# A change to a kernel

A Trainium2 kernel in Tile. Each change is traced through the code before it is run; then its result is given, and at the end why.

## The inputs

From the reference program:

~~~python
D_MODEL = 1024
BATCH = 1
SEQ = 1024
DEPTH = 1
D_MIX = D_MODEL
HEAD_DIM = 64
D_ATTN = D_MIX // 2
N_Q_HEADS = D_ATTN // HEAD_DIM
N_KV_HEADS = 2
Q_PER_KV = N_Q_HEADS // N_KV_HEADS
WINDOW = 128
BLOCK = WINDOW
D_SSM = D_MIX - D_ATTN
SSM_GROUP = 16
N_SSM_GROUPS = D_SSM // SSM_GROUP
STATE = 64
D_KV = N_KV_HEADS * HEAD_DIM
D_IN = D_ATTN + 2 * D_KV + D_SSM
D_FF = ((8 * D_MODEL // 3 + 127) // 128) * 128
N_MOD = 9
EPS = 1e-6
kernel_name = "hybrid_swa_sinks_s5_macaron_sandwich_adaln"
~~~

The reference program's inputs, by name, type and shape:

~~~text
x: float32 [1, 1024, 1024]
c: float32 [1, 1024]
w_ada: float32 [1, 1024, 9216]
b_ada: float32 [1, 9216]
g_pre_ff1: float32 [1, 1024]
g_post_ff1: float32 [1, 1024]
w1_gate: float32 [1, 1024, 2816]
w1_up: float32 [1, 1024, 2816]
w1_down: float32 [1, 2816, 1024]
g_pre_mix: float32 [1, 1024]
g_post_mix: float32 [1, 1024]
w_in: float32 [1, 1024, 1280]
attn_sinks: float32 [1, 8]
ssm_a_re: float32 [1, 32, 64]
ssm_a_im: float32 [1, 32, 64]
ssm_log_step: float32 [1, 32]
ssm_b_re: float32 [1, 32, 64, 16]
ssm_b_im: float32 [1, 32, 64, 16]
ssm_c_re: float32 [1, 32, 16, 64]
ssm_c_im: float32 [1, 32, 16, 64]
ssm_d: float32 [1, 512]
ssm_w_glu: float32 [1, 512, 512]
ssm_b_glu: float32 [1, 512]
g_attn_out: float32 [1, 512]
g_ssm_out: float32 [1, 512]
w_out: float32 [1, 1024, 1024]
g_pre_ff2: float32 [1, 1024]
g_post_ff2: float32 [1, 1024]
w2_gate: float32 [1, 1024, 2816]
w2_up: float32 [1, 1024, 2816]
w2_down: float32 [1, 2816, 1024]
~~~

## The kernel

This version passes the check below. Parts that the changes do not touch are left out, as marked.

~~~python
from contextlib import ExitStack
import numpy as np
import concourse.bass as bass
import concourse.tile as tile
from concourse import mybir
from concourse.masks import make_identity
from concourse._compat import with_exitstack
F32 = mybir.dt.float32
F32R = mybir.dt.float32r
I32 = mybir.dt.int32
AF = mybir.ActivationFunctionType
ALU = mybir.AluOpType
MUL, ADD, SUB, MAX, MIN = ALU.mult, ALU.add, ALU.subtract, ALU.max, ALU.min
P = 128
D = 1024
NK = 8
NT = 8
FF = 2816
NF = FF // P
EPS = 1e-6
NH = 8
BIG = 12582912.0
NEG = -1.0e30
@with_exitstack
def tile_layer(ctx: ExitStack, tc: tile.TileContext, a: dict, out: bass.AP, stage: str = "all"):
    nc = tc.nc
    pe, act, dve, pool, sp = nc.tensor, nc.scalar, nc.vector, nc.gpsimd, nc.sync
    cp = ctx.enter_context(tc.tile_pool(name="consts", bufs=1))
    sb = ctx.enter_context(tc.tile_pool(name="slots", bufs=1))
    sm = ctx.enter_context(tc.tile_pool(name="small", bufs=4))
    ps = ctx.enter_context(tc.tile_pool(name="banks", bufs=1, space=bass.MemoryType.PSUM))
    dr = ctx.enter_context(tc.tile_pool(name="dram", bufs=1, space=bass.MemoryType.DRAM))
    uid = [0]
    def slot(tag, shape, dt=F32):
        uid[0] += 1
        return sb.tile([P] + list(shape), dt, tag=tag, name=f"{tag}_{uid[0]}")
    def bank(tag, shape=(512,)):
        uid[0] += 1
        return ps.tile([P] + list(shape), F32, tag=tag, name=f"{tag}_{uid[0]}")
    def small(n, name):
        uid[0] += 1
        return sm.tile([P, n], F32, tag=f"s_{name}_{n}", name=f"s{uid[0]}")
    class Rot:
        def __init__(self, *tags):
            self.tags, self.i = tags, 0
        def __call__(self):
            t = self.tags[self.i % len(self.tags)]
            self.i += 1
            return t
    def names(c, *idx):
        return tuple(f"{c}{i}" for i in idx)
    def split(hi, lo, src, eng=dve):
        act.copy(hi, src)
        eng.tensor_tensor(lo, src, hi.bitcast(F32), op=SUB)
    def mm3(psum, wh, wl, xh, xl, first, last, goes_on=False):
        pe.matmul(psum, wh, xh, start=first, stop=False, skip_group_check=goes_on)
        pe.matmul(psum, wh, xl, start=False, stop=False, skip_group_check=goes_on)
        pe.matmul(psum, wl, xh, start=False, stop=last, skip_group_check=goes_on)
    last_of = {}
    def pinned(f, *args):
        traced = nc.cur_bb.bb.instructions
        n = len(traced)
        r = f(*args)
        for i in list(traced[n:]):
            prev = last_of.get(i.engine)
            if prev is not None:
                tc.add_manual_dep(
                    i, prev.name, mybir.DependencyInfo(mybir.DependencyClass.NoSync, mybir.DependencyReason.DATA),
                    reason="pinned",
                )
            last_of[i.engine] = i
        return r
    tr_rot = Rot("b6", "b7")
    o_rot = Rot(*names("h", *range(8)))
    ident = cp.tile([P, P], F32, name="ident")
    make_identity(nc, ident)
    ones = cp.tile([P, 2], F32, name="ones")
    pool.memset(ones, 1.0)
    cols = cp.tile([P, 136], F32, name="cols")
    modc = cp.tile([P, 72], F32, name="modc")
    gsc = cp.tile([P, 3, 8], F32, name="gsc")
    ggc = cp.tile([P, 3, 8], F32, name="ggc")
    r8 = cp.tile([P, 16], F32, name="r8")
    rstd_a, rstd_s, ss_a = (cp.tile([P, 8], F32, name=x) for x in ("rstd_a", "rstd_s", "ss_a"))
    sink = cp.tile([P, NH], F32, name="sink")
    rows = cp.tile([8, 3, P], F32, name="rows")
    def load_c(eng):
        crow = slot("c0", [D])
        eng.dma_start(crow, a["c"].partition_broadcast(P))
        act.activation(crow, crow, AF.Silu)
        return crow
    crow = load_c(sp)
    sp.dma_start(cols, a["cols"])
    b_ada = cols[:, 0:72]
    gains = cols[:, 72:120].rearrange("p (v k) -> p v k", v=6)
    g_attn, g_ssm, b_glu, d_col = (cols[:, 120 + 4 * i : 124 + 4 * i] for i in range(4))
    x_d = [a["x"], dr.tile([NT, P, D], F32, name="x1_d"), dr.tile([NT, P, D], F32, name="x2_d"), out]
    row_d = dr.tile([3, D], F32, name="row_d")
    e_d = dr.tile([4, P, 4, 2, P], F32, name="e_d")
    f_d = dr.tile([4, P, 2, 4, P], F32, name="f_d")
    tw_d = dr.tile([4, P, 2, 512], F32, name="tw_d")
    kp_d = dr.tile([512, 240], F32, name="kp_d")
    g_ds = [dr.tile([NF // 2, 7, P, 512], F32, name=f"g_d{i}") for i in range(2)]
    def rsqrt(v, n):
        s, y = small(n, "rss"), small(n, "rsy")
        act.activation(s, v, AF.Sqrt)
        dve.reciprocal(y, s)
        dve.scalar_tensor_tensor(s, y, -0.5, y, op0=MUL, op1=MUL)
        dve.tensor_tensor(s, s, v, op=MUL)
        dve.scalar_tensor_tensor(y, s, 1.5, y, op0=ADD, op1=MUL)
        return y
    def rstd_of(ss, n, count):
        v = small(n, "rsv")
        dve.tensor_scalar(v, ss, 1.0 / count, EPS, op0=MUL, op1=ADD)
        return rsqrt(v, n)
    def row_rstd(src, junk):
        ss = small(1, "ss")
        act.activation(junk, src, AF.Square, accum_out=ss)
        return rstd_of(ss, 1, D)
    def ada_load(j, tag):
        w = slot(tag, [D])
        pool.dma_start(w, a["w_ada"][j])
        return w
    def ada_block(j, w, crow=crow):
        return dve.tensor_tensor_reduce(w, w, crow, 1.0, b_ada[:, j : j + 1], MUL, ADD, modc[:, j : j + 1])
    def ada_half(j, h, w, crow):
        start = (modc if h else b_ada)[:, j : j + 1]
        dve.tensor_tensor_reduce(w, w, crow[:, 512 * h : 512 * h + 512], 1.0, start, MUL, ADD, modc[:, j : j + 1])
    def mod(v):
        return modc[:, 8 * v : 8 * v + 8]
    def gate_row(n, v, half):
        g = ggc[:, n, :]
        if half:
            dve.scalar_tensor_tensor(g, mod(v), 0.5, gains[:, 2 * n + 1, :], op0=MUL, op1=MUL)
        else:
            dve.tensor_tensor(g, mod(v), gains[:, 2 * n + 1, :], op=MUL)
    def gate_store(n):
        pt = bank(tr_rot(), [P])
        pe.transpose(pt[0:8, :], ggc[:, n, :], ident)
        act.copy(rows[:, n, :], pt[0:8, :])
        pool.dma_start(row_d[n].rearrange("(k p) -> k p", p=P), rows[:, n, :])
    def scale_cols(n, v, ks=slice(0, 8)):
        dve.scalar_tensor_tensor(gsc[:, n, ks], mod(v)[:, ks], 1.0, gains[:, 2 * n, ks], op0=ADD, op1=MUL)
    def load_row(n, tag):
        r = slot(tag, [D])
        sp.dma_start(r, row_d[n].partition_broadcast(P))
        return r
    def turned(xs, b, scale=None):
        pt = bank(tr_rot(), [4, P])
        for kk in range(4):
            k = 4 * b + kk
            xk = xs[:, k * P : (k + 1) * P]
            if scale is None:
                pe.transpose(pt[:, kk, :], xk, ident)
            else:
                pe.matmul(pt[:, kk, :], xk, scale, start=True, stop=True)
        return pt
# ... lines 158 to 175 left out
    def by_j(x, c, n):
        return x.rearrange("p (j c) -> p j c", j=8)[:, :, c : c + n]
    def to_mix(t, xs, stage, b, i):
        pt = turned(xs, b)
        for kk in range(4):
            k = 4 * b + kk
            dst, src = by_j(stage[k], 16 * i, 16), pt[:, kk, :].rearrange("p (j l) -> p j l", j=8)
            scale, shift = gsc[:, 1, k : k + 1], mod(3)[:, k : k + 1]
            if b == 0:
                act.activation(dst, src, AF.Identity, scale=scale, bias=shift)
            else:
                dve.tensor_scalar(dst, src, scale, shift, op0=MUL, op1=ADD)
    def split_mix(ts, stage, hm, ks):
        for k in ks:
            split(*(by_j(x[k], 16 * ts[0], 16 * len(ts)) for x in hm), by_j(stage[k], 0, 16 * len(ts)))
    def epilogue(n, t, f, grow, x_tag, j_tag, g_tag, normed, eng=dve):
        xt, junk, g = slot(x_tag, [D]), slot(j_tag, [D]), slot(g_tag, [D])
        sp.dma_start(xt, x_d[n][t])
        r = row_rstd(f, junk)
        eng.tensor_tensor(g, f, grow, op=MUL)
        dve.scalar_tensor_tensor(xt, g, r[:, 0:1], xt, op0=MUL, op1=ADD)
        sp.dma_start(x_d[n + 1][t], xt)
        if normed:
            r = row_rstd(xt, f)
            act.activation(f, xt, AF.Identity, scale=r[:, 0:1])
# ... lines 201 to 225 left out
    class Weights:
        ORDER = ("1", "5", "6", "2", "7", "3", "4")
        def __init__(self, w, first_tags, eng):
            self.w, self.first_tags, self.eng = w, first_tags, eng
            self.seq = [(u, m) for u in range(2, NF) for m in self.ORDER]
            self.raw, self.state, self.ops, self.n = {}, {}, {}, 0
            self.src, self.summed = {}, set()
            self.r_rot = Rot(*names("r", 0, 1, 2, 3))
            self.w_rot = Rot(*names("w", 0, 1, 2, 3))
            self.t_rot = Rot("t0", "t1")
        def load(self, u, c):
            if u >= NF or (u, c) in self.raw:
                return
            r = slot(self.r_rot(), [2, 512])
            sp.dma_start(r, self.w[u // 2, u % 2, c])
            self.raw[u, c] = r
            self.state.setdefault(u, {})
        def first(self, c):
            for u in range(2):
                self.load(u, c)
                for f in range(2):
                    op = slot(self.w_rot() if c == 0 else self.first_tags[2 * u + f], [2, 512], F32R)
                    split(op[:, 0], op[:, 1], self.raw[u, c][:, f], self.eng if c == 0 else dve)
                    self.ops[u, f, c] = op
# ... lines 250 to 268 left out
        def conv(self, upto):
            while self.n < min(upto, len(self.seq)):
                u, m = self.seq[self.n]
                self.sum(self.n)
                op = slot(self.w_rot(), [2, 512], F32R)
                split(op[:, 0], op[:, 1], self.src.pop(self.n))
                self.ops[u, m] = op
                self.n += 1
                if m == "4":
                    for i in range(2):
                        self.load(u + 2, i)
                self.sum(self.n)
    A_OF = {"1": "a11", "2": "a12", "3": "s4", "4": "a22", "5": "s1", "6": "s2", "7": "s3"}
    class GateUp:
        def __init__(self, n, wt, hf, slots, eng):
            self.g_d, self.wt, self.hf, self.slots, self.eng = g_ds[n // 2], wt, hf, slots, eng
            self.pb_rot = Rot(*names("b", 0, 1, 2, 3, 4, 5))
            self.A, self.pb, self.st = {}, {}, {}
        def q(self, r, c, k):
            return self.hf[4 * c + k][:, 512 * r : 512 * r + 512]
        def put(self, name, k, src):
            o = slot(self.slots[name][k], [2, 512], F32R)
            split(o[:, 0], o[:, 1], src, self.eng if name == "a12" and k % 2 else dve)
            self.A.setdefault(name, []).append(o)
        def block(self, r, c, k):
            self.put(f"a{r + 1}{c + 1}", k, self.q(r, c, k))
        def s12(self):
            q = self.q
            for k in range(4):
                dve.tensor_tensor(q(1, 1, k), q(1, 0, k), q(1, 1, k), op=ADD)
                self.put("s1", k, q(1, 1, k))
                dve.tensor_tensor(q(1, 0, k), q(0, 0, k), q(1, 0, k), op=SUB)
            for k in range(4):
                dve.tensor_tensor(q(1, 1, k), q(1, 1, k), q(0, 0, k), op=SUB)
                self.put("s2", k, q(1, 1, k))
                dve.tensor_tensor(q(0, 1, k), q(0, 1, k), q(1, 1, k), op=SUB)
        def s34(self):
            for k in range(4):
                self.put("s3", k, self.q(1, 0, k))
            for k in range(4):
                self.put("s4", k, self.q(0, 1, k))
        def first(self, r, c, between=None):
            for k in range(4):
                x = self.A[f"a{r + 1}{c + 1}"][k]
                for u in range(2):
                    for f in range(2):
                        if c == 0 and k == 0:
                            self.pb[r, u, f] = bank(f"b{4 * r + 2 * u + f}")
                        w = self.wt.ops[u, f, c][:, :, k * P : (k + 1) * P]
                        mm3(self.pb[r, u, f], w[:, 0], w[:, 1], x[:, 0], x[:, 1], c == 0 and k == 0, c == 1 and k == 3)
                if between:
                    between(k)
        def first_done(self, r):
            for f in range(2):
                s = slot(o_rot(), [512])
                act.activation(s, self.pb[r, 0, f], AF.Silu)
                dve.tensor_tensor(s, s, self.pb[r, 1, f], op=MUL)
                self.result(0, r, f, s)
            if r == 1:
                with tc.high_priority():
                    self.sums(0, [slot(o_rot(), [512]) for _ in range(4)])
        def result(self, pair, r, f, s):
            self.st[r, f] = s
            if (r, f) != (1, 0):
                sp.dma_start(self.g_d[pair, {(0, 0): 0, (0, 1): 1, (1, 1): 3}[r, f]], s)
        def sums(self, pair, dst):
            a11, a12, a21, a22 = (self.st[i] for i in ((0, 0), (0, 1), (1, 0), (1, 1)))
            s1, s2, s3, s4 = dst
            for m, d, x, y, op in ((7, s3, a11, a21, SUB), (5, s1, a21, a22, ADD), (6, s2, s1, a11, SUB), (3, s4, a12, s2, SUB)):
                self.eng.tensor_tensor(d, x, y, op=op)
                sp.dma_start(self.g_d[pair, m - 1], d)
        def rest(self, hook, pin):
            U = {}
            wt = self.wt
            CHAIN = {"1": 0, "6": 0, "7": 0, "4": 0, "5": 1, "3": 1, "2": 2}
            def step(u, m):
                op, x = wt.ops.pop((u, m)), self.A[A_OF[m]]
                st = U.setdefault(u, {})
                opens = m in "152"
                if opens:
                    st["b", CHAIN[m]] = bank(self.pb_rot())
                pb = st["b", CHAIN[m]]
                for k in range(4):
                    wk = op[:, :, k * P : (k + 1) * P]
                    mm3(pb, wk[:, 0], wk[:, 1], x[k][:, 0], x[k][:, 1], opens and k == 0, k == 3, m in "6743")
                def done(r, f, src, dst):
                    if u % 2 == 0:
                        act.activation(dst, src, AF.Silu)
                        st[r, f] = dst
                    else:
                        s = U[u - 1][r, f]
                        dve.tensor_tensor(s, s, src, op=MUL)
                        self.result(u // 2, r, f, s)
                def new(key):
                    st[key] = slot(o_rot(), [512])
                    return st[key]
                def add(dst):
                    dve.tensor_tensor(dst, dst, pb, op=ADD)
                    return dst
                if m == "1":
                    act.copy(new("c11"), pb)
                elif m == "5":
                    act.copy(new("c22"), pb)
                elif m == "6":
                    act.copy(new("c12"), pb)
                elif m == "2":
                    done(0, 0, add(st["c11"]), st["c11"])
                elif m == "7":
                    done(1, 1, add(st["c22"]), st["c22"])
                elif m == "3":
                    done(0, 1, add(st["c12"]), st["c12"])
                elif m == "4":
                    done(1, 0, pb, new("c21") if u % 2 == 0 else None)
                    if u % 2:
                        self.sums(u // 2, [st["c11"], st["c22"], st["c12"], slot(o_rot(), [512])])
            for i, (u, m) in enumerate(wt.seq):
                pin(wt.conv, i + 3)
                pin(step, u, m)
                hook(i)
    NH_F = NF // 2
    PRODUCTS = ("1", "2", "6", "5", "3", "7")
    BANK_OF = {"1": 0, "6": 0, "7": 0, "4": 0, "2": 4, "5": 4, "3": 4}
    def down(n, wd, then, hook, last):
        g_d = g_ds[n // 2]
        ns = len(PRODUCTS) * NH_F
        L, R, raw, ops, late_ops, last_raw, last_ops = {}, {}, {}, {}, {}, {}, {}
        raw_rots = [Rot(*names("a", 20, 21, 22, 23)), Rot(*names("a", 11, 12, 13, 14, 15, 27)), o_rot]
        a_rot, w_rot, piece_rot = Rot(*names("r", 0, 1, 2, 3)), Rot(*names("w", 0, 1, 2, 3)), Rot("t0", "t1")
        last_rot = Rot("a27", "w0", "w1", "r1")
        t1s, pb = {}, {}
        pieces = [(t, c, min(4, NH_F - c)) for t in range(4) for c in range(0, NH_F, 4)]
        state = {"load": 0, "sum": 0, "conv": 0, "lload": 0, "lconv": 0}
        def upto(key, n_, most, f):
            while state[key] < min(n_, most):
                f(state[key])
                state[key] += 1
        def load(s):
            m, i = PRODUCTS[s // NH_F], s % NH_F
            g = slot(raw_rots[0 if s < 4 else 1 if m != "7" else 2](), [512])
            sp.dma_start(g, g_d[i, int(m) - 1])
            raw[s] = g
            if m in "12":
                c = int(m) - 1
                if c == 0:
                    L[i], R[i] = slot(f"a{i}", [2, 512]), slot(f"a{16 + i}", [2, 512])
                for h, x in enumerate((L, R)):
                    tc.keep_in_program_order(sp.dma_start(x[i][:, c], wd[i, c, :, h]))
        def sums(s):
            m, i = PRODUCTS[s // NH_F], s % NH_F
            if m == "2":
                dve.tensor_tensor(R[i][:, 0], R[i][:, 1], R[i][:, 0], op=SUB)
            elif m == "6":
                dve.tensor_tensor(L[i][:, 0], L[i][:, 0], R[i][:, 0], op=ADD)
            elif m == "5":
                t1s[i] = slot(piece_rot(), [512])
                dve.tensor_tensor(t1s[i], R[i][:, 1], L[i][:, 0], op=SUB)
            elif m == "3":
                dve.tensor_tensor(L[i][:, 1], L[i][:, 1], L[i][:, 0], op=SUB)
        def conv(s):
            m, i = PRODUCTS[s // NH_F], s % NH_F
            upto("load", s + 1, ns, load)
            upto("sum", s + 1, ns, sums)
            src = t1s.pop(i) if m == "5" else {"1": L, "2": L, "6": L, "3": R, "7": R}[m][i][:, m in "23"]
            g = raw.pop(s)
            x, w = slot(a_rot(), [2, 512], F32R), slot(w_rot(), [2, 512], F32R)
            split(x[:, 0], x[:, 1], g)
            split(w[:, 0], w[:, 1], src)
            ops[s] = (x, w)
            upto("load", s + 7 if s > 3 else s + 5, ns, load)
        def last_load(s):
            t, c, nc_ = pieces[s]
            g = slot(piece_rot(), [nc_, P])
            sp.dma_start(g, g_d[c : c + nc_, 3, :, t * P : (t + 1) * P].rearrange("i p t -> p i t"))
            last_raw[s] = g
        def last_conv(s):
            upto("lload", s + 1, len(pieces), last_load)
            g = last_raw.pop(s)
            x = slot(last_rot(), [2, pieces[s][2], P], F32R)
            split(x[:, 0], x[:, 1], g)
            last_ops[s] = x
            upto("lload", s + 3, len(pieces), last_load)
# ... lines 450 to 517 left out
    AT = (1, 1, 0, 1, 0, 1, 0, 1, 0, 1, 0, 1)
    mb = Rot(*names("b", *range(8)))
    class Stream:
        def __init__(self, items, r_rot, ahead):
            self.items, self.r_rot, self.ahead = items, r_rot, ahead
            self.raw, self.ready, self.i = {}, {}, 0
        def load(self, upto):
            while self.i < min(upto, len(self.items)):
                ap, shape = self.items[self.i][:2]
                r = slot(self.r_rot(), shape)
                sp.dma_start(r, ap)
                self.raw[self.i] = r
                self.i += 1
# ... lines 531 to 544 left out
        def get(self, i):
            self.conv(i)
            return self.ready.pop(i)
    QKV = (0, 2, 1, 3, 4, 5)
    def mix_streams():
        sets = [("w2", "w3"), ("w0", "w1"), ("q4", "q3"), ("q0", "q1"), ("q2", "q5"), ("q6", "q7")]
        ins = [(a["w_qkv"][i], [NK, P], *sets[j]) for j, i in enumerate(QKV)]
        us = [(a["w_u"][i], [2, 512], f"q{2 * i}", f"q{2 * i + 1}") for i in range(4)]
        outs = [("a24", "a25"), ("a26", "a27"), ("w0", "w1"), ("w2", "w3")]
        outs2 = outs[:2] + [("a0", "a1"), ("a2", "a3")]
        late = [(a["w_out"][i], [D], *outs[i], g_attn[:, i : i + 1]) for i in range(4)]
        late += [(a["w_glu"][i], [4, P], f"h{4 + 2 * (i % 2)}", f"h{5 + 2 * (i % 2)}") for i in range(4)]
        shares = [(a["w_out"][4 + i], [D], *outs2[i], g_ssm[:, i : i + 1]) for i in range(4)]
        return Stream(ins, Rot(*names("r", 2, 3, 0, 1)), 3), Stream(us, Rot("w2", "w3"), 1), Stream(late, Rot("a14", "a15", "a14", "a15", "r0", "c0", "r0", "c0"), 1), Stream(shares, Rot(*names("w", 0, 1, 2, 3)), 3)
    def mix(hm, st, st_u, late, shares, todo, start):
        def hk(k, lo):
            return hm[lo][k]
# ... lines 562 to 594 left out
        A = {}
# ... lines 596 to 631 left out
        def at_turn(t):
            nk = 1 if t == 0 else 2
            pr = A.pop(t)
            A[t] = {}
            for kv in range(2):
                for b in range(2 - nk, 2):
                    pt = bank(mb(), [4, P])
                    for m in range(4):
                        pe.transpose(pt[:, m, :], pr[4 * kv + m][:, b * P : (b + 1) * P], ident)
                    A[t][kv, b] = ph, pl = slot(o_rot(), [512], F32R), slot(o_rot(), [512], F32R)
                    split(ph, pl, pt.rearrange("p m q -> p (m q)"))
# ... lines 643 to 661 left out
        def ss_load(q):
            e = slot(f"q{q % 2}", [4, 2, P])
            tw = slot(f"q{2 + q % 2}", [2, 512])
            f = slot(f"q{4 + q % 2}", [2, 4, P])
            tt = slot(f"q{6 + q % 2}", [8, P])
            sp.dma_start(e, e_d[q])
            sp.dma_start(tw, tw_d[q])
            for j in range(8):
                src = kp_d[q * P : (q + 1) * P, 112 - 16 * j : 240 - 16 * j].rearrange("(g h) w -> h g w", g=8)
                sp.dma_start(tt[16 * j : 16 * j + 16], src)
            sp.dma_start(f, f_d[q])
            B[q] = dict(e=e, tw=tw, f=f, t=tt)
        def at(n):
            if 3 <= n < NT + 3:
                at_values(n - 3)
            if 2 <= n < NT + 2:
                at_turn(n - 2)
            if n < NT:
                at_scores(n)
        wu, un = [], []
        def project_u(j):
            pb = bank(mb())
            for k in range(NK):
                hh, hl = (hk(k, lo)[:, j * P : (j + 1) * P] for lo in range(2))
                wh, wl = (w[:, k % 2, :] for w in wu[k // 2])
                pe.matmul(pb, hh, wh, start=k == 0, stop=False)
                pe.matmul(pb, hh, wl, start=False, stop=False)
                pe.matmul(pb, hl, wh, start=False, stop=k == NK - 1)
            for q in range(4):
                act.copy(un[q][:, :, j, :], pb[:, q * P : (q + 1) * P].rearrange("p (g h) -> p g h", g=8))
# ... lines 692 to 707 left out
        B = {}
# ... lines 709 to 723 left out
        W = [slot(t, [2, 512]) for t in names("a", 4, 5, 6)]
# ... lines 725 to 748 left out
            def v3(x):
                return x.rearrange("p (g c) -> p g c", g=4)[:, :, 0 : P - 1]
# ... lines 751 to 779 left out
        def y_split(q):
            y_hl[q] = tuple(slot(t, [D], F32R) for t in names("q", *((0, 2), (4, 6), (1, 3), (5, 7))[q]))
            split(*y_hl[q], y_t[q])
        acc = []
        def out_a(t):
            acc.append(slot(("r1", "r2", "r3", "a14", "a15", "a4", "a5", "a6")[t], [D]))
            tk = slice(t * P, (t + 1) * P)
            for dh in range(2):
                dk = slice(dh * 512, dh * 512 + 512)
                pb = bank(mb())
                for m in range(4):
                    mm3(pb, mix_a[0][m][:, tk], mix_a[1][m][:, tk], wo[m][0][:, dk], wo[m][1][:, dk], m == 0, m == 3)
                dve.tensor_scalar(acc[t][:, dk], pb, rstd_a[:, t : t + 1], None, op0=MUL)
        wo, mix_a = [], []
        def more(n):
            if n < NT + 3:
                at(n)
            if n == NT + 2:
                late.load(1)
                dve.tensor_copy(rstd_a, rstd_of(ss_a, 8, 512))
                mix_a.extend([slot(f"a{16 + 4 * i + m}", [D], F32R) for m in range(4)] for i in range(2))
                for m in range(4):
                    split(mix_a[0][m], mix_a[1][m], ag[m])
                wo.extend(late.get(i) for i in range(4))
            return n + 1
# ... lines 805 to 865 left out
        g2 = start(hf)
        wt = g2.wt
        x_rot = Rot("a10", "a11")
        def turn(t):
            to_hf(t, acc[t], hf, 2, 2)
        for t in range(NT):
# ... lines 872 to 895 left out
            if t >= 6:
                for k in range(3) if t == 6 else (3,):
                    g2.block(0, 0, k)
        if stage == "mix":
            return None
        g2.first(0, 0, lambda k: turn({0: 5, 2: 6}[k]) if k % 2 == 0 else None)
        for k in range(4):
            g2.block(0, 1, k)
        wt.first(1)
        g2.first(0, 1, lambda k: turn(7) if k == 1 else None)
        for k in range(4):
            g2.block(1, 0, k)
        g2.first(1, 0)
        for k in range(4):
            g2.block(1, 1, k)
        return g2
    def prep_steps():
        spr = ctx.enter_context(tc.tile_pool(name="ssm", bufs=1))
        V = {}
        def T(name, shape=(16,)):
            if name not in V:
                V[name] = spr.tile([P] + list(shape), F32, name=name)
            return V[name]
        def exp_(dst, x):
            y, n, r, q, m = T("ex_y"), T("ex_n"), T("ex_r"), T("ex_q"), T("ex_m")
            tc.keep_in_program_order(dve.tensor_scalar(y, x, -150.0, 89.0, op0=MAX, op1=MIN))
            dve.tensor_scalar(n, y, 1.4426950408889634, BIG, op0=MUL, op1=ADD)
            dve.tensor_scalar(n, n, BIG, None, op0=SUB)
            dve.scalar_tensor_tensor(r, n, -0.693359375, y, op0=MUL, op1=ADD)
            dve.scalar_tensor_tensor(r, n, 2.12194440e-4, r, op0=MUL, op1=ADD)
            dve.tensor_scalar(q, r, 1.0 / 5040, None, op0=MUL)
            for c in (1.0 / 720, 1.0 / 120, 1.0 / 24, 1.0 / 6, 0.5, 1.0):
                dve.scalar_tensor_tensor(q, q, c, r, op0=ADD, op1=MUL)
            dve.tensor_scalar(m, n, 0.5, BIG, op0=MUL, op1=ADD)
            dve.tensor_scalar(m, m, BIG, None, op0=SUB)
            dve.tensor_tensor(n, n, m, op=SUB)
            dve.tensor_scalar(m.bitcast(I32), m, 127.0, 8388608.0, op0=ADD, op1=MUL)
            dve.tensor_scalar(n.bitcast(I32), n, 127.0, 8388608.0, op0=ADD, op1=MUL)
            dve.scalar_tensor_tensor(q, q, 1.0, m, op0=ADD, op1=MUL)
            dve.tensor_tensor(dst, q, n, op=MUL)
        def step_base():
# ... lines 937 to 940 left out
            V["pw"] = q1[:, 256:544].rearrange("p (r g j) -> p r g j", r=2, g=16)
            V["cv"] = q1[:, 544:672]
            V["bb"] = q2[:, 0:512].rearrange("p (r g h) -> p r g h", r=2, g=16)
            V["bd"] = q2[:, 512:768].rearrange("p (r g b h) -> p r g b h", r=2, g=4, b=2)
            V["u1"] = q2[:, 768:832].rearrange("p (g w) -> p g w", g=16)
            V["u2"] = q2[:, 832:896].rearrange("p (g w) -> p g w", g=16)
            sp.dma_start(V["bc"], a["ssm_bc"])
            sp.dma_start(V["cv"], a["k_iota"].partition_broadcast(P))
            sp.dma_start(T("delta", (16,)), a["k_delta"])
            pool.memset(T("hpi", (1,)), 1.5707963267948966)
            are, aim, ls = (V["par"][:, i, :] for i in range(3))
            dt, zr, zi, rr = T("dt"), T("zr"), T("zi"), T("rr")
            exp_(dt, ls)
            dve.tensor_tensor(zr, are, dt, op=MUL)
            dve.tensor_tensor(zi, aim, dt, op=MUL)
            exp_(rr, zr)
            dve.tensor_tensor(r8, rr, rr, op=MUL)
            dve.tensor_tensor(r8, r8, r8, op=MUL)
            dve.tensor_tensor(r8, r8, r8, op=MUL)
            n, rd, t1, t2 = T("n"), T("rd"), T("t1"), T("t2")
            dve.tensor_scalar(n, zi, 0.15915494309189535, BIG, op0=MUL, op1=ADD)
            dve.tensor_scalar(n, n, BIG, None, op0=SUB)
            two_pi, src = 6.283185307179586, zi
            for bits in (5, 13, 21):
                c = np.round(two_pi * 2.0**bits) / 2.0**bits
                dve.scalar_tensor_tensor(rd, n, -float(c), src, op0=MUL, op1=ADD)
                two_pi, src = two_pi - c, rd
            dve.scalar_tensor_tensor(rd, n, -float(two_pi), rd, op0=MUL, op1=ADD)
            dve.tensor_scalar(rd, rd, 3.1415925, -3.1415925, op0=MIN, op1=MAX)
            f8, fh, fl = T("f8"), T("fh"), T("fl")
            dve.tensor_scalar(f8, rd, 8.0 * 0.15915494309189535, None, op0=MUL)
            dve.tensor_scalar(n, f8, BIG, None, op0=ADD)
            dve.tensor_scalar(n, n, BIG, None, op0=SUB)
            dve.tensor_tensor(f8, f8, n, op=SUB)
            dve.tensor_scalar(fh, f8, 3072.0, None, op0=ADD)
            dve.tensor_scalar(fh, fh, 3072.0, None, op0=SUB)
            dve.tensor_tensor(fl, f8, fh, op=SUB)
            sn, cs = T("sn"), T("cs")
            act.activation(sn, rd, AF.Sin)
            dve.scalar_tensor_tensor(t1, rd, -1.0, rd, op0=MUL, op1=MIN)
            act.activation(cs, t1, AF.Sin, bias=V["hpi"][:, 0:1])
            pw = V["pw"]
            pr, pi = pw[:, 0], pw[:, 1]
            dve.memset(pr[:, :, 0], 1.0)
            dve.memset(pi[:, :, 0], 0.0)
            dve.tensor_tensor(pr[:, :, 1], rr, cs, op=MUL)
            dve.tensor_tensor(pi[:, :, 1], rr, sn, op=MUL)
            u1, u2 = V["u1"], V["u2"]
# ... lines 989 to 996 left out
                dve.tensor_tensor(v1, ar, bi, op=MUL)
                dve.tensor_tensor(v2, ai, br, op=MUL)
                dve.tensor_tensor(pi[:, :, 1 + w : 1 + 2 * w], v1, v2, op=ADD)
            rv = V["rv"]
            for j in range(8):
                dve.tensor_copy(rv[:, :, :, j], pw[:, :, :, 7 - j])
            nr, den = T("nr"), T("den")
            ni = pi[:, :, 1]
            dve.tensor_scalar(nr, pr[:, :, 1], 1.0, None, op0=SUB)
            tc.keep_in_program_order(dve.tensor_tensor(t1, are, are, op=MUL))
            dve.tensor_tensor(t2, aim, aim, op=MUL)
            dve.tensor_tensor(den, t1, t2, op=ADD)
            dve.reciprocal(den, den)
            kr, ki = T("kr"), T("ki")
            dve.tensor_tensor(t1, nr, are, op=MUL)
            dve.tensor_tensor(t2, ni, aim, op=MUL)
            dve.tensor_tensor(t1, t1, t2, op=ADD)
            dve.tensor_tensor(kr, t1, den, op=MUL)
            dve.tensor_tensor(t1, ni, are, op=MUL)
            dve.tensor_tensor(t2, nr, aim, op=MUL)
            dve.tensor_tensor(t1, t1, t2, op=SUB)
            dve.tensor_tensor(ki, t1, den, op=MUL)
            bc = V["bc"].rearrange("p v (g h) -> p v g h", g=16)
            bb = V["bb"]
            tm = slot("q3", [16, 16])
            krb = kr.unsqueeze(2).broadcast_to([P, 16, 16])
            kib = ki.unsqueeze(2).broadcast_to([P, 16, 16])
# ... lines 1024 to 1029 left out
        def cmul(dr_, di_, ar, ai, br, bi, tm, neg):
            dve.tensor_tensor(dr_, ar, br, op=MUL)
            dve.tensor_tensor(tm, ai, bi, op=MUL)
            dve.tensor_tensor(dr_, dr_, tm, op=SUB)
            dve.tensor_tensor(di_, ar, bi, op=MUL)
            dve.tensor_tensor(tm, ai, br, op=MUL)
            if neg:
                dve.scalar_tensor_tensor(di_, di_, -1.0, tm, op0=MUL, op1=SUB)
            else:
                dve.tensor_tensor(di_, di_, tm, op=ADD)
        def step_e(q):
            gs = slice(4 * q, 4 * q + 4)
            G = {}
            def compute():
                G["g"] = gr, gi = [slot(t, [4, 8, 16]) for t in ("q3", "q4")]
                tm = slot("q5", [4, 8, 16])
                sh = [P, 4, 8, 16]
                rv, bb = V["rv"], V["bb"]
                pr, pi = (rv[:, i, gs, :].unsqueeze(3).broadcast_to(sh) for i in range(2))
                br, bi = (bb[:, i, gs, :].unsqueeze(2).broadcast_to(sh) for i in range(2))
                cmul(gr, gi, pr, pi, br, bi, tm, False)
            def products():
                et = slot("c0", [4, 2, P])
                for ri, g in enumerate(G["g"]):
                    pt = bank(tr_rot(), [4, P])
                    for k in range(4):
                        pe.transpose(pt[:, k, :], g[:, k].rearrange("p j h -> p (j h)"), ident)
                    act.copy(et[:, :, ri, :], pt)
                pool.dma_start(e_d[q], et)
            return compute, products
        def step_f(q):
            gs = slice(4 * q, 4 * q + 4)
            G = {}
            def compute():
# ... lines 1064 to 1077 left out
                for gp in range(2):
                    pool.tensor_copy(bd[64 * gp : 64 * gp + 64, :, :, gp, :], bb[64 * gp : 64 * gp + 64, :, gs, :])
                for ri, f in enumerate((fr, fi)):
                    pool.dma_start(f_d[q, :, ri].rearrange("p g (k h) -> p g k h", k=8), f[:, :, 1:9, :])
            def products():
                bd = V["bd"]
                pk = bank(tr_rot(), [P])
                for g in range(4):
                    for ri, f in enumerate(G["f"]):
                        pe.matmul(
                            pk[32 * g : 32 * g + 32, :],
# ... lines 1089 to 1092 left out
                        )
                ks = slot("c0", [P])
                act.copy(ks, pk)
                dve.scalar_tensor_tensor(ks[:, 0:16], V["delta"], d_col[:, q : q + 1], ks[:, 0:16], op0=MUL, op1=ADD)
                pool.dma_start(kp_d[q * P : (q + 1) * P, 112:240], ks)
            return compute, products
        def step_tw(q):
            ang, n, t = (slot(x, [4, P]) for x in ("q3", "q4", "q5"))
            for g in range(4):
                act.mul(ang[:, g, :], V["cv"], V["fh"][:, 4 * q + g : 4 * q + g + 1])
            for g in range(4):
                act.mul(t[:, g, :], V["cv"], V["fl"][:, 4 * q + g : 4 * q + g + 1])
            for i in range(2):
                dve.tensor_scalar(n, ang, BIG, BIG, op0=ADD, op1=SUB)
                dve.tensor_tensor(ang, ang, n, op=SUB)
                if i == 0:
                    dve.tensor_tensor(ang, ang, t, op=ADD)
            act.activation(n, ang, AF.Abs)
            tw = slot("c0", [2, 4, P])
            act.activation(tw[:, 0], n, AF.Sin, bias=V["hpi"][:, 0:1], scale=-6.283185)
            act.activation(tw[:, 1], ang, AF.Sin, scale=6.283185)
            pool.dma_start(tw_d[q], tw.rearrange("p r g c -> p r (g c)"))
        def two(f, q):
            f(q)
            f(q + 1)
        steps = [step_base, lambda: two(step_tw, 0), lambda: two(step_tw, 2)]
        parts = [f(q) for q in range(4) for f in (step_e, step_f)]
        steps.append(parts[0][0])
        for i in range(1, 8):
            steps.append(lambda i=i: (parts[i - 1][1](), parts[i][0]()))
        steps.append(parts[7][1])
        return steps
    hf = [slot(f"q{k}", [D]) for k in range(NK)]
    w1 = Weights(a["w1_gu"], names("a", 4, 5, 6, 7), dve)
    g1 = GateUp(0, w1, hf, {
        "a11": names("a", 16, 17, 18, 19), "a12": names("a", 20, 21, 22, 23), "s1": names("a", 24, 25, 26, 27),
        "s2": names("a", 0, 1, 2, 3), "s3": names("a", 4, 5, 6, 7), "a21": names("a", 8, 9, 10, 11),
        "s4": names("a", 8, 9, 10, 11), "a22": names("a", 12, 13, 14, 15)}, dve)
    ada_rot = Rot(*names("a", 8, 9, 10, 11, 12, 13, 14, 15, 20, 21, 22, 23, 12, 13, 14, 15))
    def load_in_order(tag, src, shape=(D,)):
        w = slot(tag, shape)
        tc.keep_in_program_order(sp.dma_start(w, src))
        return w
    def norm_diag(t, c):
        r = row_rstd(xs[t], slot(f"a{24 + t}", [D]))
        diag = slot(f"h{4 * c + t}", [P])
        dve.tensor_scalar(diag, ident, r[:, 0:1], None, op0=MUL)
        return diag
    def ada_in(k, ws):
        for j, w in zip((8 + k, k), ws):
            ada_block(j, w)
        scale_cols(0, 1, slice(k, k + 1))
    def modulate(r, k):
        x = g1.q(r, k // 4, k % 4)
        dve.tensor_scalar(x, x, gsc[:, 0, k : k + 1], mod(0)[:, k : k + 1], op0=MUL, op1=ADD)
    def loads(c):
        xs = [load_in_order(f"a{4 * c + t}", x_d[0][4 * c + t]) for t in range(4)]
        ada = []
        for k in range(4 * c, 4 * c + 4):
            if k % 4 == 3:
                for u in range(2):
                    w1.load(u, c)
            ada.append([load_in_order(ada_rot(), a["w_ada"][j]) for j in (8 + k, k)])
        return xs, ada
# ... lines 1157 to 1178 left out
    g1.first(0, 1)
    sp.dma_start(sink, a["sinks"].partition_broadcast(P))
    def second_half(g):
        for i in range(2):
            g.wt.load(2, i)
        for i in range(2):
            g.wt.load(3, i)
        g.first_done(0)
        g.wt.conv(3)
        g.s12()
        g.first(1, 1)
        g.first_done(1)
        g.s34()
    second_half(g1)
    ada_rest = [j for v in (2, 4, 3, 7, 6) for j in range(8 * v, 8 * v + 8)]
    rest_rot = Rot(*names("q", *range(6)))
    prep, prep_at, ada_raw = [], [], []
    def ada_step(i):
        while ada_rest and len(ada_raw) < 5:
            j = ada_rest.pop(0)
            ada_raw.append((j, ada_load(j, rest_rot())))
        if i % 14 in (1, 2, 3, 4, 5, 6, 7, 8, 9, 11):
            ada_block(*ada_raw.pop(0))
        if not ada_raw:
            gate_row(0, 2, True)
            scale_cols(1, 4)
            scale_cols(2, 7)
            prep.extend(prep_steps())
            prep_at.extend([i + 1, i + 14, i + 20] + [i + 27 + 5 * k for k in range(len(prep) - 3)])
    def hook1(i):
        if i >= 4 and (ada_rest or ada_raw):
            pinned(ada_step, i)
        elif prep and i == prep_at[0]:
            prep_at.pop(0)
            prep.pop(0)()
            if len(prep_at) == 10:
                gate_store(0)
    late_ada, late_raw = [(j, h) for j in range(40, 48) for h in range(2)], []
    def hook2(s):
        i = s % NH_F
        if s < NH_F:
            while prep and (i % 2 or i == NH_F - 1):
                prep.pop(0)()
                if i < NH_F - 1:
                    break
        elif s >= 2 * NH_F - 4:
            if not late_c:
                late_c.append(load_c(pool))
            while late_ada and len(late_raw) < 4:
                j, h = late_ada.pop(0)
                w = slot(f"h{(2 * j + h) % 8}", [512])
                pool.dma_start(w, a["w_ada"][j][:, 512 * h : 512 * h + 512])
                late_raw.append((j, h, w))
            if s >= 2 * NH_F and late_raw:
                ada_half(*late_raw.pop(0), late_c[0])
    late_c = []
    g1.rest(hook1, pinned)
    ins, us, late, shares = mix_streams()
    hm = [[], []]
    stages = {}
    def to_mix_(f, t):
        if t == 0:
            for lo in range(2):
                hm[lo].extend(slot(f"a{8 * lo + k}", [D], F32R) for k in range(NK))
        ts = [t for t in {0: (0, 1, 2, 3), 4: (4, 5), 5: (4, 5)}.get(t, (t,))]
        stage = stages.setdefault(ts[0], [])
        def steps(t, b):
            if not stage and len(ts) > 1:
                stage.extend(slot(f"h{k}", [P * len(ts)]) for k in range(NK))
            elif not stage:
                for i in range(2):
                    x = slot(f"t{i}" if t == 6 else f"h{i}", [4, P])
                    stage.extend(x[:, k] for k in range(4))
            to_mix(t, f[t], stage, b, t - ts[0])
        todo = [lambda t=t, b=b: steps(t, b) for t in (ts if t == 0 else [t]) for b in range(2)]
# ... lines 1254 to 1256 left out
    def before_mix():
        gate_row(1, 5, False)
        gate_store(1)
        ins.load(3)
        ins.conv(0)
    def dump(n):
        for t in range(NT):
            xt = slot("q0", [D])
            sp.dma_start(xt, x_d[n][t])
            sp.dma_start(out[t], xt)
# ... lines 1267 to 1269 left out
    def start(hf):
        return GateUp(2, Weights(a["w2_gu"], names("a", 16, 17, 18, 19), pool), hf, {
            "a11": names("a", 7, 9, 14, 15), "a12": names("a", 20, 21, 22, 23), "a21": names("a", 24, 25, 26, 27),
            "s4": names("a", 24, 25, 26, 27), "a22": names("a", 10, 11, 12, 13), "s1": names("a", 8, 4, 5, 6),
            "s2": names("a", 0, 1, 2, 3), "s3": names("a", 16, 17, 18, 19)}, pool)
    g2 = mix(hm, ins, us, late, shares, todo, start)
    if stage in ("u", "ypre"):
        return
    if stage == "mix":
        return dump(2)
    second_half(g2)
    last_c, last_ada, last_raw = [], list(range(64, 72)), []
    def hook3(i):
        if not last_c:
            last_c.append(load_c(pool))
        while last_ada and len(last_raw) < 3:
            j = last_ada.pop(0)
            last_raw.append((j, ada_load(j, rest_rot())))
        if last_raw and i > 3 and i % 2:
            ada_block(*last_raw.pop(0), last_c[0])
        if i == 40:
            gate_row(2, 8, True)
            gate_store(2)
    g2.rest(hook3, lambda f, *args: f(*args))
    down(2, a["w2_d"], None, lambda i: None, lambda: None)
def _cols(v, n):
    return np.asarray(v, dtype=np.float32).reshape(n, P).T
def layout(i):
    g = {k: np.asarray(v) for k, v in i.items()}
    c = np.ascontiguousarray
    o = {}
    o["x"] = c(g["x"][0].reshape(NT, 16, 8, D).transpose(0, 2, 1, 3).reshape(NT, P, D))
    o["c"] = c(g["c"][0])
    o["w_ada"] = c(g["w_ada"][0].T.reshape(72, P, D))
    heads = np.arange(512).reshape(2, 4, 64).transpose(1, 0, 2).reshape(512)
    gains = ["g_pre_ff1", "g_post_ff1", "g_pre_mix", "g_post_mix", "g_pre_ff2", "g_post_ff2"]
# ... lines 1306 to 1321 left out
    def states(v):
        return v.reshape((16, P) + v.shape[2:]).swapaxes(0, 1)
# ... lines 1324 to 1328 left out
    o["k_delta"] = c(np.tile(np.eye(16, dtype=np.float32), (8, 1)))
# ... lines 1330 to 1336 left out
def unlayout(y):
    return np.ascontiguousarray(y.reshape(NT, 8, 16, D).transpose(0, 2, 1, 3)).reshape(1, NT * P, D)
_OUT = (NT, P, D)
def kernel(**inputs):
# ... lines 1341 to 1344 left out
    for name, v in layout(inputs).items():
        arrays[f"in_{name}"] = v
        aps[name] = nc.dram_tensor(f"in_{name}", v.shape, mybir.dt.from_np(v.dtype), kind="ExternalInput").ap()
    out = nc.dram_tensor("out_x", _OUT, F32, kind="ExternalOutput").ap()
# ... lines 1349 to 1353 left out
~~~

## The check

Each version is built for the chip and then run in the instruction-level simulator with its race detector on. The run must end, and the outputs must be finite and agree with the reference within bounds. A version can fail by a data race, a semaphore race, a deadlock, NaN or inf, wrong values, a read of memory that it has not written, or a refusal by the build. The simulator fills memory that was never written with NaN and refuses most reads of bytes that still belong to an earlier tile. Tile gives a tile its slot at its first write; tiles of one tag take their slots in the order in which the code first writes them, while other ready work may be reordered; a deadlock over slots is found when the kernel is built.

## Change 1, to the kernel above

~~~diff
--- before.py
+++ after.py
@@ -86,7 +86,7 @@
     rows = cp.tile([8, 3, P], F32, name="rows")
     def load_c(eng):
         crow = slot("c0", [D])
-        eng.dma_start(crow, a["c"].partition_broadcast(P))
+        tc.keep_in_program_order(eng.dma_start(crow, a["c"].partition_broadcast(P)))
         act.activation(crow, crow, AF.Silu)
         return crow
     crow = load_c(sp)
@@ -335,7 +335,7 @@
             a11, a12, a21, a22 = (self.st[i] for i in ((0, 0), (0, 1), (1, 0), (1, 1)))
             s1, s2, s3, s4 = dst
             for m, d, x, y, op in ((7, s3, a11, a21, SUB), (5, s1, a21, a22, ADD), (6, s2, s1, a11, SUB), (3, s4, a12, s2, SUB)):
-                self.eng.tensor_tensor(d, x, y, op=op)
+                dve.tensor_tensor(d, x, y, op=op)
                 sp.dma_start(self.g_d[pair, m - 1], d)
         def rest(self, hook, pin):
             U = {}
@@ -387,6 +387,7 @@
                 hook(i)
     NH_F = NF // 2
     PRODUCTS = ("1", "2", "6", "5", "3", "7")
+    LAG = 4
     BANK_OF = {"1": 0, "6": 0, "7": 0, "4": 0, "2": 4, "5": 4, "3": 4}
     def down(n, wd, then, hook, last):
         g_d = g_ds[n // 2]
@@ -410,14 +411,19 @@
             if m in "12":
                 c = int(m) - 1
                 if c == 0:
-                    L[i], R[i] = slot(f"a{i}", [2, 512]), slot(f"a{16 + i}", [2, 512])
-                for h, x in enumerate((L, R)):
-                    tc.keep_in_program_order(sp.dma_start(x[i][:, c], wd[i, c, :, h]))
+                    L[i] = slot(f"a{i}", [2, 512])
+                tc.keep_in_program_order(sp.dma_start(L[i][:, c], wd[i, c, :, 0]))
+            if LAG <= s < 2 * NH_F + LAG:
+                c, i = divmod(s - LAG, NH_F)
+                if c == 0:
+                    R[i] = slot(f"a{16 + i}", [2, 512])
+                tc.keep_in_program_order(sp.dma_start(R[i][:, c], wd[i, c, :, 1]))
         def sums(s):
             m, i = PRODUCTS[s // NH_F], s % NH_F
-            if m == "2":
-                dve.tensor_tensor(R[i][:, 0], R[i][:, 1], R[i][:, 0], op=SUB)
-            elif m == "6":
+            k = s - NH_F - LAG
+            if 0 <= k < NH_F:
+                dve.tensor_tensor(R[k][:, 0], R[k][:, 1], R[k][:, 0], op=SUB)
+            if m == "6":
                 dve.tensor_tensor(L[i][:, 0], L[i][:, 0], R[i][:, 0], op=ADD)
             elif m == "5":
                 t1s[i] = slot(piece_rot(), [512])
@@ -909,7 +915,7 @@
         for k in range(4):
             g2.block(1, 1, k)
         return g2
-    def prep_steps():
+    def prep_phases():
         spr = ctx.enter_context(tc.tile_pool(name="ssm", bufs=1))
         V = {}
         def T(name, shape=(16,)):
@@ -918,7 +924,7 @@
             return V[name]
         def exp_(dst, x):
             y, n, r, q, m = T("ex_y"), T("ex_n"), T("ex_r"), T("ex_q"), T("ex_m")
-            tc.keep_in_program_order(dve.tensor_scalar(y, x, -150.0, 89.0, op0=MAX, op1=MIN))
+            dve.tensor_scalar(y, x, -150.0, 89.0, op0=MAX, op1=MIN)
             dve.tensor_scalar(n, y, 1.4426950408889634, BIG, op0=MUL, op1=ADD)
             dve.tensor_scalar(n, n, BIG, None, op0=SUB)
             dve.scalar_tensor_tensor(r, n, -0.693359375, y, op0=MUL, op1=ADD)
@@ -950,13 +956,16 @@
             pool.memset(T("hpi", (1,)), 1.5707963267948966)
             are, aim, ls = (V["par"][:, i, :] for i in range(3))
             dt, zr, zi, rr = T("dt"), T("zr"), T("zi"), T("rr")
+            yield
             exp_(dt, ls)
             dve.tensor_tensor(zr, are, dt, op=MUL)
             dve.tensor_tensor(zi, aim, dt, op=MUL)
+            yield
             exp_(rr, zr)
             dve.tensor_tensor(r8, rr, rr, op=MUL)
             dve.tensor_tensor(r8, r8, r8, op=MUL)
             dve.tensor_tensor(r8, r8, r8, op=MUL)
+            yield
             n, rd, t1, t2 = T("n"), T("rd"), T("t1"), T("t2")
             dve.tensor_scalar(n, zi, 0.15915494309189535, BIG, op0=MUL, op1=ADD)
             dve.tensor_scalar(n, n, BIG, None, op0=SUB)
@@ -979,6 +988,7 @@
             act.activation(sn, rd, AF.Sin)
             dve.scalar_tensor_tensor(t1, rd, -1.0, rd, op0=MUL, op1=MIN)
             act.activation(cs, t1, AF.Sin, bias=V["hpi"][:, 0:1])
+            yield
             pw = V["pw"]
             pr, pi = pw[:, 0], pw[:, 1]
             dve.memset(pr[:, :, 0], 1.0)
@@ -1000,10 +1010,11 @@
             rv = V["rv"]
             for j in range(8):
                 dve.tensor_copy(rv[:, :, :, j], pw[:, :, :, 7 - j])
+            yield
             nr, den = T("nr"), T("den")
             ni = pi[:, :, 1]
             dve.tensor_scalar(nr, pr[:, :, 1], 1.0, None, op0=SUB)
-            tc.keep_in_program_order(dve.tensor_tensor(t1, are, are, op=MUL))
+            dve.tensor_tensor(t1, are, are, op=MUL)
             dve.tensor_tensor(t2, aim, aim, op=MUL)
             dve.tensor_tensor(den, t1, t2, op=ADD)
             dve.reciprocal(den, den)
@@ -1096,32 +1107,42 @@
                 dve.scalar_tensor_tensor(ks[:, 0:16], V["delta"], d_col[:, q : q + 1], ks[:, 0:16], op0=MUL, op1=ADD)
                 pool.dma_start(kp_d[q * P : (q + 1) * P, 112:240], ks)
             return compute, products
-        def step_tw(q):
-            ang, n, t = (slot(x, [4, P]) for x in ("q3", "q4", "q5"))
-            for g in range(4):
-                act.mul(ang[:, g, :], V["cv"], V["fh"][:, 4 * q + g : 4 * q + g + 1])
-            for g in range(4):
-                act.mul(t[:, g, :], V["cv"], V["fl"][:, 4 * q + g : 4 * q + g + 1])
+        TW = {}
+        def tw_angles(q):
+            at = slot(("q3", "q5")[q % 2], [2, 4, P])
+            for i, f in enumerate(("fh", "fl")):
+                for g in range(4):
+                    act.mul(at[:, i, g, :], V["cv"], V[f][:, 4 * q + g : 4 * q + g + 1])
+            TW[q] = at, slot(("q4", "q6")[q % 2], [4, P])
+        def tw_turns(q):
+            at, n = TW[q]
+            ang, t = at[:, 0], at[:, 1]
             for i in range(2):
                 dve.tensor_scalar(n, ang, BIG, BIG, op0=ADD, op1=SUB)
                 dve.tensor_tensor(ang, ang, n, op=SUB)
                 if i == 0:
                     dve.tensor_tensor(ang, ang, t, op=ADD)
+        def tw_store(q):
+            at, n = TW.pop(q)
+            ang = at[:, 0]
             act.activation(n, ang, AF.Abs)
             tw = slot("c0", [2, 4, P])
             act.activation(tw[:, 0], n, AF.Sin, bias=V["hpi"][:, 0:1], scale=-6.283185)
             act.activation(tw[:, 1], ang, AF.Sin, scale=6.283185)
             pool.dma_start(tw_d[q], tw.rearrange("p r g c -> p r (g c)"))
-        def two(f, q):
-            f(q)
-            f(q + 1)
-        steps = [step_base, lambda: two(step_tw, 0), lambda: two(step_tw, 2)]
+        yield from step_base()
+        for q in range(6):
+            yield
+            for f, k in ((tw_angles, q), (tw_turns, q - 1), (tw_store, q - 2)):
+                if 0 <= k < 4:
+                    f(k)
         parts = [f(q) for q in range(4) for f in (step_e, step_f)]
-        steps.append(parts[0][0])
-        for i in range(1, 8):
-            steps.append(lambda i=i: (parts[i - 1][1](), parts[i][0]()))
-        steps.append(parts[7][1])
-        return steps
+        for i in range(9):
+            yield
+            if i > 0:
+                parts[i - 1][1]()
+            if i < 8:
+                parts[i][0]()
     hf = [slot(f"q{k}", [D]) for k in range(NK)]
     w1 = Weights(a["w1_gu"], names("a", 4, 5, 6, 7), dve)
     g1 = GateUp(0, w1, hf, {
@@ -1192,7 +1213,7 @@
     second_half(g1)
     ada_rest = [j for v in (2, 4, 3, 7, 6) for j in range(8 * v, 8 * v + 8)]
     rest_rot = Rot(*names("q", *range(6)))
-    prep, prep_at, ada_raw = [], [], []
+    prep, stored, ada_raw = [], [], []
     def ada_step(i):
         while ada_rest and len(ada_raw) < 5:
             j = ada_rest.pop(0)
@@ -1203,33 +1224,31 @@
             gate_row(0, 2, True)
             scale_cols(1, 4)
             scale_cols(2, 7)
-            prep.extend(prep_steps())
-            prep_at.extend([i + 1, i + 14, i + 20] + [i + 27 + 5 * k for k in range(len(prep) - 3)])
+            prep.append(prep_phases())
     def hook1(i):
         if i >= 4 and (ada_rest or ada_raw):
             pinned(ada_step, i)
-        elif prep and i == prep_at[0]:
-            prep_at.pop(0)
-            prep.pop(0)()
-            if len(prep_at) == 10:
-                gate_store(0)
+        elif prep and i % 4 == 3:
+            pinned(next, prep[0], None)
+            if not stored:
+                pinned(gate_store, 0)
+                stored.append(0)
     late_ada, late_raw = [(j, h) for j in range(40, 48) for h in range(2)], []
     def hook2(s):
         i = s % NH_F
         if s < NH_F:
-            while prep and (i % 2 or i == NH_F - 1):
-                prep.pop(0)()
-                if i < NH_F - 1:
-                    break
-        elif s >= 2 * NH_F - 4:
+            if i == NH_F // 2:
+                for _ in prep[0]:
+                    pass
+        elif s >= 2 * NH_F + 4:
             if not late_c:
-                late_c.append(load_c(pool))
+                late_c.append(load_c(sp))
             while late_ada and len(late_raw) < 4:
                 j, h = late_ada.pop(0)
                 w = slot(f"h{(2 * j + h) % 8}", [512])
-                pool.dma_start(w, a["w_ada"][j][:, 512 * h : 512 * h + 512])
+                tc.keep_in_program_order(sp.dma_start(w, a["w_ada"][j][:, 512 * h : 512 * h + 512]))
                 late_raw.append((j, h, w))
-            if s >= 2 * NH_F and late_raw:
+            if s >= 2 * NH_F + 8 and late_raw:
                 ada_half(*late_raw.pop(0), late_c[0])
     late_c = []
     g1.rest(hook1, pinned)
@@ -1277,7 +1296,7 @@
         return
     if stage == "mix":
         return dump(2)
-    second_half(g2)
+    pinned(second_half, g2)
     last_c, last_ada, last_raw = [], list(range(64, 72)), []
     def hook3(i):
         if not last_c:
@@ -1285,12 +1304,13 @@
         while last_ada and len(last_raw) < 3:
             j = last_ada.pop(0)
             last_raw.append((j, ada_load(j, rest_rot())))
-        if last_raw and i > 3 and i % 2:
+        if last_raw and i > 8 and i % 2:
             ada_block(*last_raw.pop(0), last_c[0])
         if i == 40:
             gate_row(2, 8, True)
+        if i == 44:
             gate_store(2)
-    g2.rest(hook3, lambda f, *args: f(*args))
+    g2.rest(lambda i: pinned(hook3, i), pinned)
     down(2, a["w2_d"], None, lambda i: None, lambda: None)
 def _cols(v, n):
     return np.asarray(v, dtype=np.float32).reshape(n, P).T
~~~

### Trace

1. The diff, in order.
 - `load_c`: the DMA into tag `c0` is kept in program order.
 - `sums` in GateUp: the four operations move from `self.eng` to `dve`. Tags `h0`..`h7` are unchanged.
 - `down`: `LAG = 4`. The R loads (tags `a16`..`a26`) and the R1-R0 subtraction come four steps later. L stays in `a0`..`a10`.
 - `prep_phases`: `prep_steps` becomes a generator, and `step_base` gets five yields. Two order keeps are dropped.
 - `step_tw` is cut into `tw_angles`, `tw_turns` and `tw_store`. Tags are `q3`/`q5` ([2, 4, P]) and `q4`/`q6` ([4, P]), staged over six phases. Parts follow over nine phases.
 - `hook1`: one phase every fourth i, pinned, and `gate_store(0)` pinned after the first.
 - `hook2`: the remainder of the generator runs at i == 5. The late `w_ada` loads go to `sp` and start later.
 - `second_half(g2)`, `hook3` and the steps of `g2.rest` are pinned. `ada_block` starts after i = 8, and `gate_store(2)` runs at i = 44.

2. `load_c` and `sums`. `crow` is still written by the DMA before `act.activation(crow, crow, AF.Silu)`, so this is a dataflow edge within one tile. In `sums` the operands are fp32 SBUF tiles, which VectorE may read and write. For g1 `self.eng` was already `dve`. Closed.

3. `down`: is R complete before each use? `divmod(s - LAG, NH_F)` with NH_F = 11 gives these loads.
 - s = 4: R[0] column 0, which creates `a16`.
 - s = 14: R[10] column 0.
 - s = 15: R[0] column 1.
 - s = 25: R[10] column 1.
 `sums` has k = s - 15, so at s = 15 it subtracts R[0], at s = 20 R[5] and at s = 25 R[10]. `upto("load", s + 1, ns, load)` precedes the sums. Product "6" starts at s = 22 with R[0][:, 0], subtracted at 15, and product "6" for i = 10 is at s = 32, after 25. Products "5", "3" and "7" come later still. Closed on values.

4. `down`: slots. Raw tiles for s = 0..3 use `a20`..`a23`, and R[4]..R[7] take the same tags at s = 8..11. After conv(3) the loads reach only index 7 (s + 5 = 8). Load 8 is written after conv(4)'s own splits, when all four raw tiles have been read. Closed by `upto("load", s + 7 if s > 3 else s + 5, ns, load)`.

5. When do the phases run? `ada_rest` has 40 entries. `ada_block` fires on ten residues of 14 from i = 4.
 - i = 4..11: 7 blocks.
 - i = 15..25: 17 in total.
 - i = 29..39: 27.
 - i = 43..53: 37.
 - i = 57, 58, 59: 40.
 `prep.append(prep_phases())` therefore runs at i = 59. `wt.seq` has 20 * 7 = 140 entries, so `i % 4 == 3` gives i = 63, 67, .., 139, which is 20 calls of `next`. The generator yields 5 + 6 + 9 = 20 times. The calls run 20 of its 21 segments, and `for _ in prep[0]` in `hook2` runs the last, `parts[7][1]()`. No phase is lost. Closed.

6. Base segments. The yields fall between statements; `dt`, `zr`, `rr`, `rd`, `cs` stay local or in V. The removed `keep_in_program_order` calls leave ordinary dependences, and pinning adds an order per engine. Closed.

7. Sizes of the angle tiles. `at` is 2 * 4 * 128 = 1024 floats, equal to the [D] tiles of tags `q3` and `q5`. `n` is 512 floats. No growth.

8. The angle pipeline by hand, over `((tw_angles, q), (tw_turns, q - 1), (tw_store, q - 2))`.
 - Call 7 (i = 87), q = 0: `tw_angles(0)` writes at(0) in `q3`.
 - Call 8 (i = 91), q = 1: `tw_angles(1)` writes at(1) in `q5`, then `tw_turns(0)` runs.
 - Call 9 (i = 95), q = 2: `tw_angles(2)`, then `tw_turns(1)`, then `tw_store(0)`.
 In call 9 `slot(("q3", "q5")[q % 2], [2, 4, P])` asks for `q3` again. Is at(0) finished by then? No. `tw_store(0)` still reads it through `ang = at[:, 0]`, in `act.activation(n, ang, AF.Abs)` and `act.activation(tw[:, 1], ang, AF.Sin, scale=6.283185)`, both later in the program.

9. Can the tag hold both tiles? The pool is `tc.tile_pool(name="slots", bufs=1)`, so `q3` has one slot. The first write of at(2), `act.mul(at[:, 0, 0, :], ...)`, needs the release of at(0). That release depends on every accessor of at(0), the two activations of `tw_store(0)` among them.

10. Could the scheduler issue `tw_store(0)` before that `act.mul`? Without extra edges it might, since only data dependences would bind them. But `hook1` calls `pinned(next, prep[0], None)`. `pinned` walks the newly traced instructions and gives each an edge to the previous one on its engine: `tc.add_manual_dep(i, prev.name, ...)`. The muls of `tw_angles(2)` and the activations of `tw_store(0)` are both on ScalarE, traced within the same call and in that order. The activations must therefore follow the muls.

11. The circle is this: `act.mul` of at(2) waits for the release of at(0); the release waits for the Sin activation of `tw_store(0)`; that activation is pinned behind `act.mul` of at(2). Nothing in it depends on timing. The NoSync kind of the edge does not help, because it orders the instructions at scheduling, where slots are handed out. The same pattern comes again at q = 3 with `q5`, at(3) against at(1). Tag `q4` is free of it: n(2) is first written by `tw_turns(2)`, one phase after `tw_store(0)`.

12. Late `w_ada` loads. `hook2` starts them at s = 26, with consumption from s = 30 by `if s >= 2 * NH_F + 8 and late_raw`. Sixteen halves need s = 30..45, below ns = 66. Each `h` tag returns after eight halves while at most four are outstanding. Closed on count. The unprinted part of `down` is not judged.

13. Pinning of `second_half(g2)` and `g2.rest`. The pinning of `g2.rest` matches g1's pinned `rest`. In `hook3` eight blocks run at i = 9, 11, .., 23, long before `gate_row(2, 8, True)` at 40 and the store at 44. Closed on count.

14. Weighing. The `q3` circle is certain on every schedule and sits in printed lines, and it should be met while the kernel is built, before any value is computed. The reordered R loads and the phase count trace clean. The forecast is a deadlock over the single slot of tag `q3`, at the ninth phase.

Verdict before the run: it deadlocks (chance of passing: 4 in 100).

### Result

The version deadlocked.

~~~text
DeadlockException: Deadlock detected!
Tile a20_598_4089 (needed by I-4090, InstDMACopy from kernel.py::409) is waiting for a slot of tag 'a20' of pool 'slots' (bufs=1); all of that tag's slots are held by a20_122_579.
Tile a21_602_4099 (needed by I-4100, InstDMACopy from kernel.py::409) is waiting for a slot of tag 'a21' of pool 'slots' (bufs=1); all of that tag's slots are held by a21_124_590.
Tile a22_604_4103 (needed by I-4104, InstDMACopy from kernel.py::409) is waiting for a slot of tag 'a22' of pool 'slots' (bufs=1); all of that tag's slots are held by a22_126_601.
Tile a23_606_4107 (needed by I-4108, InstDMACopy from kernel.py::409) is waiting for a slot of tag 'a23' of pool 'slots' (bufs=1); all of that tag's slots are held by a23_128_612.
Tile a11_608_4111 (needed by I-4112, InstDMACopy from kernel.py::409) is waiting for a slot of tag 'a11' of pool 'slots' (bufs=1); all of that tag's slots are held by a11_165_836.
Tile a12_613_4123 (needed by I-4124, InstDMACopy from kernel.py::409) is waiting for a slot of tag 'a12' of pool 'slots' (bufs=1); all of that tag's slots are held by a12_123_583.
Tile a13_618_4135 (needed by I-4136, InstDMACopy from kernel.py::409) is waiting for a slot of tag 'a13' of pool 'slots' (bufs=1); all of that tag's slots are held by a13_125_594.
Tile q3_448_2999 (needed by I-3000, InstActivation from kernel.py::1115) is waiting for a slot of tag 'q3' of pool 'slots' (bufs=1); all of that tag's slots are held by q3_424_2820.
Tile a14_627_4163 (needed by I-4164, InstDMACopy from kernel.py::409) is waiting for a slot of tag 'a14' of pool 'slots' (bufs=1); all of that tag's slots are held by a14_127_605.
If the tiles on a line above must be live at the same time, raise bufs= for their tag or give some of them another tag.
  line 1369, in kernel: with tile.TileContext(nc, schedule_with_timeline_sim=True) as tc:
~~~

## Trying a fix

Step 11 found this: q3_448_2999, needed by the InstActivation at line 1115 in `tw_angles`, waits for q3_424_2820, which is at(0). A repair can trace `tw_store(q - 2)` before the muls; that mends `q5` too. The `a` lines likely queue behind it.

~~~diff
--- before.py
+++ after.py
@@ -1134,5 +1134,5 @@
         for q in range(6):
             yield
-            for f, k in ((tw_angles, q), (tw_turns, q - 1), (tw_store, q - 2)):
+            for f, k in ((tw_store, q - 2), (tw_angles, q), (tw_turns, q - 1)):
                 if 0 <= k < 4:
                     f(k)
~~~

Both activations of `tw_store(0)` now precede the muls of at(2), so the pins and the release of `q3` point the same way, and likewise for `q5` at q = 3. The turns of tile q - 2 were traced one phase earlier. No phase count or tile size changes. What remains open is the left-out tags of `step_f`, and a second circle in the newly pinned g2 or the later loads of `down`; the printed order there traces clean. Chance of passing: 80 in 100.

The patched version passed the check.

The pass confirms the cause for `q3`, and the phases, later R loads and pinned g2 ran with it; the patched version was not run on a chip. The patch cures the fault for the check. It gives up tracing `tw_angles(q)` ahead of `tw_store(q - 2)`, which one slot does not allow once both are pinned on ScalarE. "Both activations of `tw_store(0)`": it has three, of which two read at(0). No run tested `q5` alone. `likely` marks the `a` lines as inferred.

## Why change 1 failed

With `bufs=1`, no access to a tag's tile may be ordered behind the first write of that tag's next tile. An order pinned per engine does this when such an access is on the writer's engine and is traced after it, or when it follows the write through a chain of dependences and pins. The rule comes from the pool's declaration and from `pinned`; the message bears it out. In the first kernel, `step_tw` read its `q3` tile to the end before the next q, and its steps were not pinned.

On a chip. The build stops while the instructions are being ordered, so no program exists and nothing reaches a chip.

The trace in hindsight. The forecast was right. Steps 8 to 11 decided it, and they hold. The recount agrees: `prep.append` at i = 59, first call at 63, call 9 at i = 95, 20 calls for 21 segments, with the last segment left to `hook2`. Step 11's second circle, at(3) against at(1) on `q5`, is not in the message; the patched version removes it by the same reordering. The later R loads, `LAG`, the late `w_ada` loads and the pinned `g2.rest` are not judged by the failing run, but stand in the patched version, which passed. Step 12 left the unprinted part of `down` unjudged.

To carry over. When a step is cut into software-pipelined stages that are pinned to program order, check for each single-slot tag that no access to the old tile is ordered behind the first write of the next tile of that tag. On one engine, trace every such access first; across engines, follow the dependences and pins for a path from that write to the access.
